# A change to a kernel

A Trainium2 kernel in Tile. Each change is traced through the code before it is run; then its result is given, and at the end why.

## The inputs

From the reference program:

~~~python
D_MODEL = 2048
BATCH = 1
SEQ = 256
DEPTH = 1
POOL_WINDOWS = (2, 4, 8, 16)
POOL_GROUPS = 4
POOL_WIDTH = D_MODEL // 2
POOL_GROUP_DIM = POOL_WIDTH // POOL_GROUPS
GLA_HEADS = 4
GLA_KEY_DIM = D_MODEL // 2
GLA_VALUE_DIM = D_MODEL
GLA_HEAD_K = GLA_KEY_DIM // GLA_HEADS
GLA_HEAD_V = GLA_VALUE_DIM // GLA_HEADS
GLA_GATE_RANK = 16
GLA_GATE_TAU = 16.0
GLA_CHUNK = 64
D_FF = -(-8 * D_MODEL // (3 * 256)) * 256
N_BRANCHES = 2
EPS = 1e-6
IN_SIZES = (POOL_WIDTH, GLA_KEY_DIM, GLA_KEY_DIM, GLA_VALUE_DIM, GLA_GATE_RANK, GLA_VALUE_DIM, N_BRANCHES * D_MODEL)
D_IN = sum(IN_SIZES)
DEPTH_2 = 2
MEM_TOKENS = 256
ROPE_THETA = 10000.0
Q_BLOCK = 128
MLA_HEADS = D_MODEL // 256
QK_NOPE_DIM = 128
QK_ROPE_DIM = 64
QK_HEAD_DIM = QK_NOPE_DIM + QK_ROPE_DIM
V_HEAD_DIM = 128
Q_LORA_RANK = D_MODEL // 4
KV_LORA_RANK = D_MODEL // 8
MLA_WIDTH = MLA_HEADS * V_HEAD_DIM
CONV_WIDTH = D_MODEL // 4
CONV_K = 3
MEM_HEADS = 4
MEM_HEAD_DIM = D_MODEL // 16
def setup_inputs(seed=0):
    out = dict(first_inputs(seed))
    for name, value in second_inputs(seed + 1).items():
        if name != "x":
            out[name + "_2"] = value
    return out
def setup_inputs(seed=0):
    import zlib
    import numpy as np
    out = dict(_drawn_inputs(seed))
    spreads = {}
    factors = {'b_branch_gates': 8.0,
     'q_norm_g_2': 8.0,
     'kv_norm_g_2': 8.0,
     'mem_norm_g_2': 8.0,
     'post_norm_g_2': 3.627}
    for name, (base, spread) in spreads.items():
        noise = np.random.default_rng([zlib.crc32(name.encode()), seed]).standard_normal(out[name].shape)
        drawn = base * np.exp(spread * noise) if base else spread * noise
        out[name] = __import__('jax').numpy.asarray(drawn.astype(out[name].dtype))
    for name, factor in factors.items():
        out[name] = (out[name] * factor).astype(out[name].dtype)
    return out
~~~

## The kernel

This version passes the check below. Parts that the changes do not touch are left out, as marked.

~~~python
from contextlib import ExitStack
import numpy as np
import concourse.bacc as bacc
import concourse.bass as bass
import concourse.tile as tile
from concourse import mybir
from concourse.bass_utils import run_bass_kernel_spmd
F32 = mybir.dt.float32
F32R = mybir.dt.float32r
I32 = mybir.dt.int32
U8 = mybir.dt.uint8
AF = mybir.ActivationFunctionType
ALU = mybir.AluOpType
AX = mybir.AxisListType
P = 128
T = 256
D = 2048
EPS = 1e-6
FF = 5632
FF_PARTS = ((0, 16), (16, 16), (32, 12))
LEVELS = (1, 2, 4, 8, 16, 32, 64)
MLA_SCALE = 192.0 ** -0.5
MEM_SCALE = 128.0 ** -0.5
LOOK = 3
SPLIT_BUFS = 5
RAW_BUFS = 3
SLOTS = 32
INV_FREQ = [float.fromhex(s) for s in (
    "0x1.0000000000000p+0 0x1.7ff2220000000p-1 0x1.1feb340000000p-1 0x1.afd1360000000p-2 "
    "0x1.43d1360000000p-2 0x1.e5a8460000000p-3 0x1.6c310e0000000p-3 0x1.111aee0000000p-3 "
    "0x1.99999a0000000p-4 0x1.33281a0000000p-4 0x1.ccab840000000p-5 0x1.59742a0000000p-5 "
    "0x1.030dc60000000p-5 0x1.84869e0000000p-6 0x1.235a720000000p-6 0x1.b4f7e40000000p-7 "
    "0x1.47ae140000000p-7 0x1.eb73600000000p-8 0x1.7089380000000p-8 0x1.145cee0000000p-8 "
    "0x1.9e7c700000000p-9 0x1.36d21a0000000p-9 0x1.d22a500000000p-10 0x1.5d931c0000000p-10 "
    "0x1.0624de0000000p-10 0x1.8929180000000p-11 0x1.26d42c0000000p-11 0x1.ba2e4a0000000p-12 "
    "0x1.4b96c00000000p-12 0x1.f1502a0000000p-13 0x1.74eea60000000p-13 0x1.17a8e40000000p-13"
).split()]
def two_pi_pieces(count):
    from fractions import Fraction
    two_pi = 2 * Fraction(31415926535897932384626433832795028841971693993751, 10 ** 49)
    out, rest = [], two_pi
    for _ in range(count):
# ... lines 43 to 54 left out
VECS = (
    [("mix_pre", 16), ("mix_post", 16), ("ffn_pre", 16), ("ffn_post", 16), ("b_gate", 8),
     ("pool_scale", 8), ("gla", 4), ("bg0", 16), ("bg1", 16)]
    + [(f"{n}{l}", w) for l in range(2) for n, w in
       (("pre", 16), ("post", 16), ("mem", 16), ("qn", 4), ("kvn", 2), ("cw0_", 4), ("cw1_", 4), ("cw2_", 4))]
)
VOFF = {}
# ... lines 62 to 65 left out
NVEC = _o
class Group:
    def __init__(self, name, kind, kt, width, n, host):
        self.name, self.kind, self.kt, self.width, self.n, self.host = name, kind, kt, width, n, host
        self.gk = min(4, kt)
        self.ng = kt // self.gk
def cols(w, spans):
    return np.concatenate([w[:, a:b] for a, b in spans], axis=1)
def plan():
    g = []
    win = lambda i: i["w_in"][0]
    gv = lambda i: np.concatenate([win(i)[:, 5120:5136], win(i)[:, 3072:5120]], axis=1)
    span = lambda o: (lambda i: [win(i)[:, o + 512 * c:o + 512 * c + 512] for c in range(4)])
    g.append(Group("p", "T", 16, 512, 2, lambda i: [win(i)[:, 512 * c:512 * c + 512] for c in range(2)]))
    g.append(Group("gv", "N", 16, 416, 4, lambda i: [gv(i)[:, 416 * c:416 * c + 416] for c in range(4)]))
    g.append(Group("gv4", "N", 16, 400, 1, lambda i: [gv(i)[:, 1664:2064]]))
    g.append(Group("wpool", "G", 4, 256, 2, lambda i: [
        np.concatenate([i["w_pool"][0, 2 * c], i["w_pool"][0, 2 * c + 1]], axis=0) for c in range(2)]))
    g.append(Group("qk", "T", 16, 512, 4, lambda i: [
        win(i)[:, o + 512 * c:o + 512 * c + 512] for c in range(2) for o in (2048, 1024)]))
    g.append(Group("bra", "T", 8, 512, 4, lambda i: [i["w_branch_a"][0][:, 512 * c:512 * c + 512] for c in range(4)]))
    g.append(Group("ga", "T", 16, 512, 4, span(7184)))
    g.append(Group("r", "T", 16, 512, 4, span(5136)))
    g.append(Group("brb", "T", 16, 512, 4, lambda i: [i["w_branch_b"][0][:, 512 * c:512 * c + 512] for c in range(4)]))
    g.append(Group("gb", "T", 16, 512, 4, span(9232)))
    g.append(Group("wout", "T", 16, 512, 4, lambda i: [i["w_out"][0][:, 512 * c:512 * c + 512] for c in range(4)]))
    mem = lambda n, l: (lambda i: [i[n][l]])
    g.append(Group("mk0", "T", 16, 512, 1, mem("w_mk_2", 0)))
    g.append(Group("mv0", "N", 16, 512, 1, mem("w_mv_2", 0)))
    for q, (t0, n) in enumerate(FF_PARTS):
        g.append(Group(f"fu{q}", "T", 16, 512, n // 2, lambda i, t0=t0, n=n: [
            np.concatenate([i["w_ffn_gate"][0][:, t * 128:t * 128 + 256], i["w_ffn_up"][0][:, t * 128:t * 128 + 256]], axis=1)
            for t in range(t0, t0 + n, 2)]))
        g.append(Group(f"fd{q}", "T", n, 512, 4, lambda i, t0=t0, n=n: [
            i["w_ffn_down"][0][t0 * 128:(t0 + n) * 128, 512 * c:512 * c + 512] for c in range(4)]))
    g.append(Group("mk1", "T", 16, 512, 1, mem("w_mk_2", 1)))
    for l in range(2):
        if l == 1:
            g.append(Group("mv1", "N", 16, 512, 1, mem("w_mv_2", 1)))
        w2 = lambda i, l=l: i["w_in_2"][l]
        uq = lambda i, l=l: i["w_uq_2"][l].reshape(512, 8, 192)
        ukv = lambda i, l=l: i["w_ukv_2"][l].reshape(256, 8, 256)
        g.append(Group(f"lat{l}", "N", 16, 416, 2, lambda i, f=w2: [f(i)[:, 0:416], f(i)[:, 416:832]]))
        g.append(Group(f"conv{l}", "T", 16, 512, 3, lambda i, f=w2: [f(i)[:, o:o + 512] for o in (1344, 1856, 832)]))
        g.append(Group(f"uqn{l}", "T", 4, 512, 2, lambda i, f=uq: [
            f(i)[:, 4 * c:4 * c + 4, :128].reshape(512, 512) for c in range(2)]))
        g.append(Group(f"uqr{l}", "N", 4, 512, 1, lambda i, f=uq: [f(i)[:, :, 128:].reshape(512, 512)]))
        g.append(Group(f"ukn{l}", "T", 2, 512, 2, lambda i, f=ukv: [
            f(i)[:, 4 * c:4 * c + 4, :128].reshape(256, 512) for c in range(2)]))
        g.append(Group(f"ukv{l}", "N", 2, 512, 2, lambda i, f=ukv: [
            f(i)[:, 4 * c:4 * c + 4, 128:].reshape(256, 512) for c in range(2)]))
        g.append(Group(f"qm{l}", "T", 16, 512, 1, lambda i, f=w2: [f(i)[:, 2368:2880]]))
        g.append(Group(f"gate{l}", "T", 16, 512, 4, lambda i, f=w2: [
            f(i)[:, 2880 + 512 * c:2880 + 512 * c + 512] for c in (2, 3, 0, 1)]))
        g.append(Group(f"wo{l}", "T", 16, 512, 4, lambda i, l=l: [
            i["w_o_2"][l][:, 512 * c:512 * c + 512] for c in range(4)]))
    return g
def pack(group, inputs):
    out = []
    for w in group.host(inputs):
        w = w.reshape(group.ng, group.gk, P, group.width)
        out.append(w.transpose(0, 2, 1, 3).reshape(group.ng, P, group.gk * group.width))
    return np.ascontiguousarray(np.concatenate(out, axis=0))
def host_arrays(inputs):
    f = {k: np.asarray(v) for k, v in inputs.items()}
    arrays = {"w_" + g.name: pack(g, f) for g in plan()}
    col = lambda v: v.reshape(-1, P).T
    src = {"mix_pre": f["norm_mix_pre"][0], "mix_post": f["norm_mix_post"][0], "ffn_pre": f["norm_ffn_pre"][0],
           "ffn_post": f["norm_ffn_post"][0], "b_gate": f["b_gate"][0], "pool_scale": f["pool_scale"][0],
           "gla": f["gla_norm"][0], "bg0": f["b_branch_gates"][0, 0], "bg1": f["b_branch_gates"][0, 1]}
    for l in range(2):
        src.update({f"pre{l}": f["pre_norm_g_2"][l], f"post{l}": f["post_norm_g_2"][l], f"mem{l}": f["mem_norm_g_2"][l],
                    f"qn{l}": f["q_norm_g_2"][l], f"kvn{l}": f["kv_norm_g_2"][l]})
        for j in range(3):
            src[f"cw{j}_{l}"] = f["conv_w_2"][l, j]
    arrays["vecs"] = np.ascontiguousarray(np.concatenate([col(src[n]) for n, _ in VECS], axis=1))
    fm = lambda a: np.ascontiguousarray(a[0].reshape(T, 4, 4, P).transpose(1, 3, 2, 0).reshape(4, P, 4 * T))
    arrays["xT"] = fm(f["x"])
    arrays["memT"] = fm(f["mem_2"])
    arrays["wgu"] = np.ascontiguousarray(f["w_gate_up"][0])
    arrays["pos"] = np.ascontiguousarray(f["positions_2"][0].reshape(2, P).T)
    arrays["c_ident"] = np.eye(P, dtype=np.float32)
    j, i = np.arange(P)[:, None], np.arange(P)[None, :]
    masks = [j == i]
# ... lines 150 to 158 left out
def strided(ap, offset, dims):
    return bass.AP(tensor=ap.tensor, offset=ap.offset + offset, ap=[list(ap.ap[0])] + [list(d) for d in dims])
class Act:
    def __init__(self, k, name, n):
        self.h = [k.newR(f"{name}h{s}") for s in range((n + 3) // 4)]
        self.l = [k.newR(f"{name}l{s}") for s in range((n + 3) // 4)]
        self.n = n
        self.ready = set()
    def hi(self, kt):
        return self.h[kt // 4][:, kt % 4, :]
    def lo(self, kt):
        return self.l[kt // 4][:, kt % 4, :]
class Kernel:
    def __init__(self, ctx, tc, ins, out, dbg=None):
        self.tc, self.nc, self.ins, self.out, self.dbg = tc, tc.nc, ins, out, dbg
        pool = lambda name, bufs, **kw: ctx.enter_context(tc.tile_pool(name=name, bufs=bufs, **kw))
# ... lines 175 to 183 left out
        self.S = {}
    def _n(self, name):
        self.uid += 1
        return f"{name}_{self.uid}"
    def newF(self, name):
        return self.slots.tile([P, 4 * T], F32, tag="slot", name=self._n(name))
    def newR(self, name):
        return self.slots.tile([P, 4, T], F32R, tag="slot", name=self._n(name))
    def aux(self, name="aux"):
        return self.pa.tile([P, 2, T], F32, tag="aux", name=self._n(name))
    def small(self, shape, tag, bufs=4, dt=F32):
        return self.sp.tile(shape, dt, tag=tag, bufs=bufs, name=self._n(tag))
    def vec(self, name, i):
        o = VOFF[name][0]
        return self.vecs[:, o + i:o + i + 1]
    def vecb(self, name, i, n):
        o = VOFF[name][0]
        return self.vecs[:, o + i:o + i + n].unsqueeze(2).to_broadcast([P, n, T])
    @staticmethod
    def f4(t):
        return t.rearrange("p (a t) -> p a t", t=T)
    @staticmethod
    def tok(ap, n):
        return ap.unsqueeze(1).to_broadcast([P, n, T])
    def show(self, name, ap):
        if self.dbg is not None:
            self.dbg(self.nc, name, ap)
    def start(self, gen):
        self.gens.append(gen)
    def advance(self):
        for g in list(self.gens):
            try:
                next(g)
            except StopIteration:
                self.gens.remove(g)
    def need(self, key):
        n = 0
        while key not in self.S:
            n += 1
            assert n < 10000, key
            self.advance()
        return self.S[key]
    def wait(self, key):
        while key not in self.S:
            yield
    def split(self, act, s, src, n=4, scale=1.0):
        nc = self.nc
        hi, lo = act.h[s][:, :n], act.l[s][:, :n]
        if scale == 1.0:
            nc.scalar.copy(hi, src)
            nc.vector.tensor_sub(lo, src, hi.bitcast(F32))
        else:
            nc.scalar.mul(hi, src, scale)
            nc.vector.scalar_tensor_tensor(lo, src, scale, hi.bitcast(F32), ALU.mult, ALU.subtract)
        act.ready.update(range(4 * s, 4 * s + n))
    def rstd(self, accs, dim, key):
        nc = self.nc
        ps = self.aux("st")
        pv = ps[:, 0, 0:2]
        for i in range(2):
            tiles = [self.f4(a)[:, g, i * P:(i + 1) * P] for a in accs for g in range(4)]
            for q, a in enumerate(tiles):
                nc.tensor.matmul(pv[:, i:i + 1], a, self.ones[:, 0:1],
                                 start=(i == 0 and q == 0), stop=(q == len(tiles) - 1), skip_group_check=True)
        ms = self.small([P, 2], "ms")
        nc.vector.tensor_scalar(ms, pv, 1.0 / dim, EPS, ALU.mult, ALU.add)
        rs = self.small([P, 2], "rs_" + key, 1)
        nc.gpsimd.tensor_tensor(rs, ms, self.mhalf, op=ALU.pow)
        dg = self.small([P, 2, P], "diag", 1)
        for i in range(2):
            nc.vector.tensor_scalar(dg[:, i], self.ident, rs[:, i:i + 1], None, ALU.mult)
        yield
        pb = self.aux("rb")
        nc.tensor.matmul(pb[:, 0], self.ones, dg.rearrange("p a b -> p (a b)"), start=True, stop=True)
        rb = self.small([P, T], "rb_" + key, 1)
        nc.scalar.copy(rb, pb[:, 0])
        return rs, rb
    def build_stream(self):
        self.subs = []
        self.granules = []
        for g in plan():
            for c in range(g.n):
                ch = {"g": g, "c": c, "ps": None, "started": set()}
                for q in range(g.ng):
# ... lines 268 to 273 left out
    def load(self, gi, parts=1):
        if gi >= len(self.granules):
            return
        gr = self.granules[gi]
        g = gr["g"]
        t = self.raw.tile([P, 4 * 512], F32, tag="raw", name=self._n("raw"))
        n = g.gk * g.width
        m = n // parts
        for q in range(parts):
            self.nc.sync.dma_start(t[:, q * m:(q + 1) * m], self.ins["w_" + g.name][gr["row"]][:, q * m:(q + 1) * m])
        gr["tile"] = t
    def do_split(self, i):
# ... lines 286 to 290 left out
        wh = self.spl.tile([P, 1024], F32R, tag="wh", name=self._n("wh"))
        wl = self.spl.tile([P, 1024], F32R, tag="wl", name=self._n("wl"))
# ... lines 293 to 297 left out
    def do_mm(self, i):
# ... lines 299 to 303 left out
        if ch["ps"] is None:
            ch["ps"] = self.pm.tile([P, 1024], F32, tag="pm", name=self._n("pm"))
# ... lines 306 to 342 left out
    def run(self):
        self.build_stream()
        self.constants()
        n = len(self.subs)
        self.begin()
        for i in range(n):
            if i + LOOK < n:
                self.do_split(i + LOOK)
            self.do_mm(i)
            self.advance()
        while self.gens:
            self.advance()
    def constants(self):
        nc, cp, ins = self.nc, self.cp, self.ins
        self.x = []
        self.vecs = cp.tile([P, NVEC], F32, name="vecs")
# ... lines 359 to 371 left out
        self.ident = cp.tile([P, P], F32, name="ident")
        nc.sync.dma_start(self.ident, ins["c_ident"])
        self.masks = cp.tile([P, (1 + len(LEVELS)) * P], U8, name="masks")
# ... lines 375 to 379 left out
        self.freq = cp.tile([P, 32], F32, name="freq")
        nc.sync.dma_start(self.freq, ins["c_freq"])
        self.pos = cp.tile([P, 2], I32, name="pos")
        nc.sync.dma_start(self.pos, ins["pos"])
        self.ones = cp.tile([P, P], F32, name="ones")
        nc.gpsimd.memset(self.ones, 1.0)
        self.mhalf = cp.tile([P, 2], F32, name="mhalf")
        nc.gpsimd.memset(self.mhalf, -0.5)
    def split_gain(self, act, kt, src, gain):
        nc = self.nc
        nc.scalar.mul(act.hi(kt), src, gain)
        nc.vector.scalar_tensor_tensor(act.lo(kt), src, gain, act.hi(kt).bitcast(F32), ALU.mult, ALU.subtract)
        act.ready.add(kt)
    def begin(self):
        nc, cp = self.nc, self.cp
        h = Act(self, "h", 16)
        self.S["h_b1"] = h
        def pair(q):
            for kt in (2 * q, 2 * q + 1):
                self.split_gain(h, kt, self.f4(self.x[kt // 4])[:, kt % 4], self.vec("mix_pre", kt))
# ... lines 400 to 402 left out
        def rest():
            for q in range(LOOK, 8):
                pair(q)
                yield
        self.start(rest())
        self.hbg = cp.tile([P, 32], F32, name="hbg")
        o = VOFF["bg0"][0]
        nc.vector.tensor_scalar(self.hbg, self.vecs[:, o:o + 32], 0.5, None, ALU.mult)
        self.hgla = cp.tile([P, 4], F32, name="hgla")
        o = VOFF["gla"][0]
        nc.vector.tensor_scalar(self.hgla, self.vecs[:, o:o + 4], 0.5, None, ALU.mult)
        self.start(self.stats_of(self.x, D, "b1", LOOK))
        self.start(self.rope_tables())
    def stats_of(self, slots, dim, key, delay=0):
        nc = self.nc
        acc = None
        for _ in range(delay):
            yield
        for s, t in enumerate(slots):
            sq = self.newF("sq")
            nc.scalar.activation(sq, t, AF.Square)
            if acc is None:
                acc = sq
            else:
                nc.vector.tensor_add(acc, acc, sq)
            yield
        rs, rb = yield from self.rstd([acc], dim, "h")
        self.S["rs_" + key], self.S["rb_" + key] = rs, rb
    def rope_tables(self):
        nc = self.nc
        for _ in range(8):
            yield
        pf = self.small([P, 2], "posf", 1)
        nc.vector.tensor_copy(pf, self.pos)
        ang = self.small([P, 2, 32], "ang", 1)
        nt = self.small([P, 2, 32], "angn", 1)
        for i in range(2):
            nc.vector.tensor_scalar(ang[:, i], self.freq, pf[:, i:i + 1], None, ALU.mult)
        magic = 12582912.0
        for e, count in ((24, 5), (12, 4), (0, 4)):
            unit = 2.0 ** e
            nc.vector.tensor_scalar(nt, ang, 1.0 / (2 * np.pi * unit), magic, ALU.mult, ALU.add)
            nc.vector.tensor_scalar(nt, nt, magic, None, ALU.subtract)
            for piece in two_pi_pieces(count):
                nc.vector.scalar_tensor_tensor(ang, nt, -piece * unit, ang, ALU.mult, ALU.add)
            yield
        nc.vector.tensor_scalar(ang, ang, 3.1415925, -3.1415925, ALU.min, ALU.max)
        sin = self.small([P, 2, 32], "sin", 1)
        cos = self.small([P, 2, 32], "cos", 1)
        nc.scalar.activation(nt, ang, AF.Abs)
        nc.scalar.activation(sin, ang, AF.Sin)
        nc.scalar.activation(cos, nt, AF.Sin, bias=float(np.pi / 2), scale=-1.0)
        self.S["rope"] = (sin, cos)
    def acts(self, name, c):
        base = name.rstrip("0123456789")
        if name in ("gv", "gv4", "p", "qk", "ga", "r", "gb"):
            return self.S["h_b1"]
        if name == "wpool":
            d = self.need(("d", c))
            return d
        if name == "bra":
            return self.S["pool"]
        if name == "brb":
            return self.S["og"]
        if name == "wout":
            return self.S["mix"]
        if base in ("mk", "mv"):
            return self.need(name[0] + "a" + name[2] + name[1])
        if base == "fu":
            return self.need("h_ffn")
        if base == "fd":
            return self.S["f" + name[2]]
        l = name[-1]
        if base in ("lat", "conv", "qm", "gate"):
            return self.need("h_l" + l)
        if base in ("uqn", "uqr"):
            return self.need("qlat" + l)
        if base in ("ukn", "ukv"):
            return self.need("kvlat" + l)
        if base == "wo":
            return self.S["y" + l]
        raise KeyError(name)
    def evac_gv(self, name, c, ps):
        nc = self.nc
        c = 4 if name == "gv4" else c
        w = 400 if c == 4 else 416
        rs = self.need("rs_b1")
        pv = ps.rearrange("p (i c) -> p i c", i=2)
        lo, hi = c * 416, c * 416 + w
        if c == 0:
            self.S["v"] = [None] * 4
            gl = self.small([P, 2, 16], "glr", 1)
            for i in range(2):
                nc.scalar.mul(gl[:, i], pv[:, i, 0:16], rs[:, i:i + 1])
            self.start(self.gate_rank(gl))
        for h in range(4):
            a, b = max(lo, 16 + 512 * h), min(hi, 16 + 512 * h + 512)
            if a >= b:
                continue
            if self.S["v"][h] is None:
                self.S["v"][h] = self.newF("v")
            v = self.S["v"][h].rearrange("p (i c) -> p i c", i=2)
            for i in range(2):
                nc.scalar.mul(v[:, i, a - 16 - 512 * h:b - 16 - 512 * h], pv[:, i, a - lo:b - lo], rs[:, i:i + 1])
    def gate_rank(self, gl):
        nc = self.nc
        yield
        ps = self.aux("glrT")
        for i in range(2):
            nc.tensor.transpose(ps[:16, 0, i * P:(i + 1) * P], gl[:, i], self.ident)
        yield
        gT = self.cp.tile([16, T], F32, name="glrT")
        nc.scalar.copy(gT, ps[:16, 0])
        self.S["glrT"] = gT
    def evac_p(self, name, c, ps):
        nc = self.nc
        p = self.newF("p")
        nc.vector.tensor_mul(self.f4(p), self.f4(ps), self.tok(self.need("rb_b1"), 4))
        self.start(self.pool_windows(c, p))
    def pool_windows(self, c, p):
        nc = self.nc
        p4 = self.f4(p)
        cnt = self.newF("count")
        nc.sync.dma_start(cnt, self.ins["c_count"][c])
        cur, step = p4, 1
        res = self.f4(self.newF("wina"))
        spare = self.f4(self.newF("winb"))
        n0 = 0
        bufs = [res, spare]
        finals = {}
        for w in (2, 4, 8, 16)[:2 * c + 2]:
            dst = bufs[0] if cur is not bufs[0] else bufs[1]
            nc.vector.tensor_add(dst[:, n0:, step:], cur[:, n0:, step:], cur[:, n0:, :T - step])
            nc.vector.tensor_copy(dst[:, n0:, :step], cur[:, n0:, :step])
            if w == (8 if c else 2):
                finals[0] = dst
                n0 = 2
            if w == (16 if c else 4):
                finals[1] = dst
            cur, step = dst, step * 2
            yield
        d = Act(self, "d", 4)
        for g in range(2):
            f = finals[g][:, 2 * g:2 * g + 2]
            nc.vector.tensor_mul(f, f, self.f4(cnt)[:, 2 * g:2 * g + 2])
            nc.vector.tensor_sub(f, f, p4[:, 2 * g:2 * g + 2])
        yield
        for g in range(2):
            f = finals[g][:, 2 * g:2 * g + 2]
            hi = d.h[0][:, 2 * g:2 * g + 2]
            nc.scalar.copy(hi, f)
            nc.vector.tensor_sub(d.l[0][:, 2 * g:2 * g + 2], f, hi.bitcast(F32))
        d.ready.update(range(4))
        self.S[("d", c)] = d
    def evac_wpool(self, name, c, ps):
        if c == 0:
            self.S["pool"] = Act(self, "pool", 8)
        a = self.S["pool"]
        for j in range(4):
            self.split_gain(a, 4 * c + j, self.f4(ps)[:, j], self.vec("pool_scale", 4 * c + j))
    def evac_qk(self, name, c, ps):
        nc = self.nc
        rb = self.need("rb_b1")
        pair = c // 2
        if c % 2 == 0:
            self.S[("kq", pair)] = None
            self.kq = [self.newF("kq").rearrange("p (q c t) -> p q c t", q=2, t=T) for _ in range(2)]
        for hh in range(2):
            src = self.f4(ps)[:, 2 * hh:2 * hh + 2]
            dst = self.kq[hh][:, c % 2]
            if c % 2 == 0:
                nc.vector.tensor_mul(dst, src, self.tok(rb, 2))
            else:
                nc.vector.scalar_tensor_tensor(dst, src, 0.0625, self.tok(rb, 2), ALU.mult, ALU.mult)
        if c % 2 == 1:
            self.start(self.gla_pair(pair, self.kq))
    def gla_pair(self, pair, kq):
        if pair:
            yield from self.wait(("o", 1))
        for hh in range(2):
            yield from self.gla_head(2 * pair + hh, kq[hh])
    def gla_head(self, h, kq):
        nc = self.nc
        gT = self.need("glrT")
        pu = self.aux("u")
        for c in range(2):
            nc.tensor.matmul(pu[:, c], self.wgu[:, (2 * h + c) * P:(2 * h + c + 1) * P], gT, start=(c == 0), stop=True,
                             skip_group_check=True)
        bf = self.newF("bf")
        bfv = bf.rearrange("p (q c t) -> p q c t", q=2, t=T)
        nc.gpsimd.memset(bfv[:, 0], 0.0)
        at = self.newF("at")
        nc.gpsimd.memset(at[:, :384], 0.0)
        yield
        e = self.newF("e")
        ev = self.f4(e)
        for c in range(2):
            b = self.vec("b_gate", 2 * h + c)
            nc.vector.tensor_scalar(bfv[:, 1, c], pu[:, c], b, 0.0, ALU.add, ALU.min)
            nc.scalar.activation(ev[:, c], pu[:, c], AF.Abs, bias=b)
        nc.scalar.activation(ev[:, 0:2], ev[:, 0:2], AF.Exp, scale=-1.0)
        nc.scalar.activation(ev[:, 0:2], ev[:, 0:2], AF.Ln, bias=1.0)
        yield
        nc.vector.tensor_sub(bfv[:, 1], bfv[:, 1], ev[:, 0:2])
        nlev = len(LEVELS) + 2
        W, PS = {}, {}
        def sel(ap, s, nb):
            return strided(ap, 0, [[2 * s, nb], [2 * T + s, 2], [1, s]])
        def prep(li):
            s = 1 << (li - 1)
            if li > 1:
                q = s // 2
                bv = strided(bf, 0, [[2 * q, T // q], [1, q]])
# ... lines 616 to 623 left out
            wv = strided(xw, 2 * T, [[2 * s, nb], [s, 2], [1, s]])
            nc.scalar.activation(xv, sel(bf, s, nb), AF.Exp, scale=1.0 / 16.0)
            nc.vector.tensor_mul(wv, xv, sel(kq, s, nb))
            W[li] = self.f4(xw)[:, 2:4]
        def products(li):
            ps = self.aux("lev")
            pv = ps.rearrange("p a t -> p (a t)").rearrange("p (a t) -> p a t", t=P)
            if li == nlev - 1:
                for c in range(2):
                    nc.tensor.matmul(pv[:, 0], W[li][:, c, :P], W[li][:, c, P:], start=(c == 0), stop=(c == 1))
            else:
                for i in range(2):
                    tk = slice(i * P, (i + 1) * P)
                    for c in range(2):
                        a = kq[:, 0, c, tk] if li == 0 else W[li][:, c, tk]
                        b = kq[:, 1, c, tk] if li == 0 else W[li][:, c, tk]
                        nc.tensor.matmul(pv[:, i], a, b, start=(i == 0 and c == 0), stop=(c == 1), skip_group_check=True)
            PS[li] = pv
            W.pop(li, None)
        atv = at[:, :384].rearrange("p (a t) -> p a t", t=P)
        def keep(li):
            pv = PS.pop(li)
            if li == nlev - 1:
                nc.vector.tensor_copy(atv[:, 1], pv[:, 0])
            else:
                m = self.masks[:, li * P:(li + 1) * P].unsqueeze(1).to_broadcast([P, 2, P])
                nc.vector.copy_predicated(strided(at, 0, [[2 * P, 2], [1, P]]), m, pv[:, 0:2])
        for st in range(nlev + 3):
            if 2 <= st < nlev + 2:
                products(st - 2)
            if 1 <= st < nlev:
                prep(st)
            if st >= 3:
                keep(st - 3)
            yield
        v = self.S["v"][h].rearrange("p (i c) -> p i c", i=2)
        o = self.newF("o")
        sq = self.newF("sq")
        o4, s4 = self.f4(o), self.f4(sq)
        for half in range(2):
            ps = self.aux("o")
            for a in range(2):
                vt = 2 * half + a
                nc.tensor.matmul(ps[:, a], v[:, 0, vt * P:(vt + 1) * P], at[:, 0:T], start=(a == 0), stop=False,
                                 skip_group_check=True)
                nc.tensor.matmul(ps[:, a, P:], v[:, 1, vt * P:(vt + 1) * P], at[:, T:T + P], start=False, stop=True,
                                 skip_group_check=True)
            yield
            nc.scalar.activation(s4[:, 2 * half:2 * half + 2], ps, AF.Square)
            g = self.hgla[:, 2 * half:2 * half + 2].unsqueeze(2).to_broadcast([P, 2, T])
            nc.vector.tensor_mul(o4[:, 2 * half:2 * half + 2], ps, g)
        yield
        _, rb = yield from self.rstd([sq], 512, "o")
        nc.vector.tensor_mul(o4, o4, self.tok(rb, 4))
        self.show(f"o{h}", o)
        self.S[("o", h)] = o
    def evac_bra(self, name, c, ps):
        if c == 0:
            self.S["ya"] = [None] * 4
        t = self.S["ya"][c] = self.newF("ya")
        self.nc.scalar.copy(t, ps)
    def evac_brb(self, name, c, ps):
        if c == 0:
            self.S["yb"] = [None] * 4
        t = self.S["yb"][c] = self.newF("yb")
        self.nc.scalar.copy(t, ps)
    def evac_r(self, name, c, ps):
# ... lines 691 to 694 left out
        nc.vector.tensor_mul(self.f4(z), self.f4(ps), self.tok(self.S["rb_b1"], 4))
        nc.scalar.activation(t, z, AF.Tanh, scale=0.5)
        yield
        nc.vector.scalar_tensor_tensor(t, t, 1.0, z, ALU.add, ALU.mult)
        yield from self.wait(("o", c))
        nc.vector.tensor_mul(t, t, self.S[("o", c)])
        yield
        self.split(self.S["og"], c, self.f4(t))
    def gate_tanh(self, c, ps, b):
        nc = self.nc
        z, t = self.newF("z"), self.newF("th")
        nc.vector.tensor_mul(self.f4(z), self.f4(ps), self.tok(self.S["rb_b1"], 4))
        for j in range(4):
            nc.scalar.activation(self.f4(t)[:, j], self.f4(z)[:, j], AF.Tanh, scale=0.5,
                                 bias=self.hbg[:, 16 * b + 4 * c + j:16 * b + 4 * c + j + 1])
        yield
        return t
    def evac_ga(self, name, c, ps):
        t = yield from self.gate_tanh(c, ps, 0)
        ya = self.S["ya"][c]
        self.nc.vector.scalar_tensor_tensor(ya, t, 1.0, ya, ALU.add, ALU.mult)
    def evac_gb(self, name, c, ps):
        nc = self.nc
        if c == 0:
            self.S["mix"] = Act(self, "mix", 16)
        t = yield from self.gate_tanh(c, ps, 1)
        nc.vector.scalar_tensor_tensor(t, t, 1.0, self.S["yb"][c], ALU.add, ALU.mult)
        yield
        nc.vector.tensor_add(t, t, self.S["ya"][c])
        yield
        self.split(self.S["mix"], c, self.f4(t), scale=0.5)
    def post(self, c, src, gain, nxt):
        nc = self.nc
        if c == 0:
            self.mg, self.acc = [], []
        sq = self.newF("sq")
        nc.scalar.activation(self.f4(sq), src, AF.Square)
# ... lines 732 to 734 left out
        if c in (1, 2):
            nc.vector.tensor_add(self.acc[0], self.acc[0], sq)
        else:
            self.acc.append(sq)
        if c == 3:
            self.start(self.finish_post(nxt))
    def finish_post(self, nxt):
        nc = self.nc
        mg, acc, x = self.mg, self.acc, self.x
        h = None
        if nxt:
            h = self.S["h_" + nxt[0]] = Act(self, "h", 16)
        yield
        _, rb = yield from self.rstd(acc, D, "post")
        if not nxt:
            for s in range(4):
                nc.vector.tensor_mul(self.f4(mg[s]), self.f4(mg[s]), self.tok(rb, 4))
                (nc.gpsimd if s in (0, 2) else nc.vector).tensor_add(x[s], x[s], mg[s])
                nc.sync.dma_start(self.out[s], x[s])
            return
        for st in range(6):
            if st < 4:
                nc.vector.tensor_mul(self.f4(mg[st]), self.f4(mg[st]), self.tok(rb, 4))
                nc.gpsimd.tensor_add(x[st], x[st], mg[st])
            if 1 <= st <= 4:
                self.gain_hi(h, st - 1, x[st - 1], nxt[1])
            if st >= 2:
                self.gain_lo(h, st - 2, x[st - 2], nxt[1])
            yield
        yield from self.stats_of(x, D, nxt[0])
    def gain_hi(self, act, s, src, gain):
        for j in range(4):
            self.nc.scalar.mul(act.hi(4 * s + j), self.f4(src)[:, j], self.vec(gain, 4 * s + j))
    def gain_lo(self, act, s, src, gain):
        for j in range(4):
            kt = 4 * s + j
            self.nc.vector.scalar_tensor_tensor(act.lo(kt), self.f4(src)[:, j], self.vec(gain, kt), act.hi(kt).bitcast(F32),
                                                ALU.mult, ALU.subtract)
            act.ready.add(kt)
    def load_x(self):
        self.x = [self.newF("x") for _ in range(4)]
        for s in range(4):
            self.nc.sync.dma_start(self.x[s], self.ins["xT"][s])
    def evac_wout(self, name, c, ps):
        if c == 0:
            self.load_x()
            self.start(self.mem_prep(0, "ma0k", "ma0v"))
        self.post(c, self.f4(ps), "mix_post", ("ffn", "ffn_pre"))
# ... lines 783 to 785 left out
        def fetch():
            s = len(raw)
            if s < 4:
                raw.append(self.newF("mem"))
                nc.sync.dma_start(raw[s], self.ins["memT"][s])
        fetch()
        fetch()
        for _ in range(4):
# ... lines 794 to 797 left out
        acc = None
# ... lines 799 to 817 left out
    def evac_mk(self, name, c, ps):
        t = self.newF("mk")
        self.nc.vector.tensor_mul(self.f4(t), self.f4(ps), self.tok(self.need("rb_mem"), 4))
        self.S[name] = self.f4(t)
        self.S.pop("ma" + name[2] + "k")
    def evac_mv(self, name, c, ps):
        rs = self.need("rs_mem")
        t = self.newF("mv")
        for i in range(2):
            self.nc.scalar.mul(t[:, 512 * i:512 * i + 512], ps[:, 512 * i:512 * i + 512], rs[:, i:i + 1])
        self.S[name] = t.rearrange("p (i c) -> p i c", i=2)
        self.S.pop("ma" + name[2] + "v")
    def evac_fu(self, name, c, ps):
        nc = self.nc
        part = int(name[2])
# ... lines 833 to 850 left out
    def evac_fd(self, name, c, ps):
        nc = self.nc
        part = int(name[2])
        if part == 0:
            if c == 0:
                self.S["dA"] = [None] * 4
# ... lines 857 to 860 left out
        nc.vector.tensor_add(t, t, ps)
        if part == 2:
            if c == 0:
                self.S.pop("f0", None)
                self.S.pop("f1", None)
                self.start(self.mem_prep(1, "ma1k"))
            self.post(c, self.f4(t), "ffn_post", ("l0", "pre0"))
    def evac_lat(self, name, c, ps):
        nc = self.nc
        l = name[-1]
        rs = self.need("rs_l" + l)
        if c == 0:
            self.ql = self.newF("ql").rearrange("p (i c) -> p i c", i=2)
            self.kl = self.newF("kl").rearrange("p (i c) -> p i c", i=2)
        for i in range(2):
            if c == 0:
                nc.scalar.mul(self.ql[:, i, 0:416], ps[:, 512 * i:512 * i + 416], rs[:, i:i + 1])
            else:
                nc.scalar.mul(self.ql[:, i, 416:512], ps[:, 512 * i:512 * i + 96], rs[:, i:i + 1])
                nc.scalar.mul(self.kl[:, i, 0:320], ps[:, 512 * i + 96:512 * i + 416], rs[:, i:i + 1])
        if c == 1:
            self.start(self.lat_norm(l, self.ql, self.kl))
            self.start(self.rope_k(l, self.kl))
    def lat_norm(self, l, ql, kl):
# ... lines 885 to 912 left out
        self.S["qlat" + l], self.S["kvlat" + l] = qa, ka
    def rotate(self, dst, src, tmp, n):
        nc = self.nc
        sin, cos = self.need("rope")
# ... lines 917 to 928 left out
        for _ in range(8):
# ... lines 930 to 969 left out
    def evac_uqn(self, name, c, ps):
        l = name[-1]
        if c == 0:
            self.S["qT" + l] = [None, None]
        t = self.S["qT" + l][c] = self.newF("qT")
        self.nc.scalar.copy(t, ps)
    def evac_ukn(self, name, c, ps):
        l = name[-1]
        if c == 0:
            self.S["kT" + l] = [None, None]
        t = self.S["kT" + l][c] = self.newF("kT")
        self.nc.scalar.copy(t, ps)
    def evac_uqr(self, name, c, ps):
        l = name[-1]
        q = self.newF("qr")
        tmp = self.newF("qrt")
        v = lambda t: t.rearrange("p (i h d) -> p i h d", i=2, d=64)
        self.rotate(v(q), v(ps), v(tmp), 8)
        self.start(self.rope_qT(l, q))
    def rope_qT(self, l, q):
        nc = self.nc
        yield
        yield
        r = self.newF("qrT")
        for a in range(2):
            ps = self.aux("qrT")
            for b in range(2):
                for i in range(2):
                    o = 512 * i + (2 * a + b) * P
                    nc.tensor.transpose(ps[:, b, i * P:(i + 1) * P], q[:, o:o + P], self.ident)
            yield
            nc.scalar.copy(self.f4(r)[:, 2 * a:2 * a + 2], ps)
        self.S["qrT" + l] = self.f4(r)
    def evac_ukv(self, name, c, ps):
        nc = self.nc
        l = name[-1]
        if c == 0:
            self.S["vN" + l] = [None, None]
        t = self.S["vN" + l][c] = self.newF("vN")
        nc.scalar.copy(t, ps)
        if c == 1:
            self.start(self.mla(l))
    def softmax_pv(self, ps, scale, v, out):
        nc = self.nc
        mx = self.small([P, 2], "mx")
        nc.vector.reduce_max(mx, ps, axis=AX.X)
        nc.vector.tensor_scalar(mx, mx, -scale, None, ALU.mult)
        pp = self.newF("prob")
        p4 = self.f4(pp)
# ... lines 1019 to 1037 left out
        nc.scalar.copy(out, po[:, 0])
    def staggered(self, gens, gap):
        active, n = [], 0
        pending = list(gens)
        while active or pending:
            if pending and n % gap == 0:
                active.append(pending.pop(0))
            n += 1
            for g in list(active):
                try:
                    next(g)
                except StopIteration:
                    active.remove(g)
            yield
    def mla(self, l):
        for key in ("qrT", "krT", "rope"):
            yield from self.wait(key + l if key != "rope" else key)
        yield from self.staggered([self.mla_head(l, h) for h in range(8)], 2)
        self.S["aout" + l] = [self.f4(t) for t in self.S["qT" + l]]
    def mla_head(self, l, h):
# ... lines 1058 to 1063 left out
        for i in range(2):
            tk = slice(i * P, (i + 1) * P)
            nc.tensor.matmul(ps[:, i], q[:, tk], k, start=(i == 0), stop=False, skip_group_check=True)
            nc.tensor.matmul(ps[:, i], qr[b:b + 64, h // 2, tk], kr[b:b + 64, :], start=False, stop=True,
                             skip_group_check=True)
        yield
        vn = self.S["vN" + l][h // 4].rearrange("p (i c) -> p i c", i=2)
        v = [vn[:, i, (h % 4) * P:(h % 4 + 1) * P] for i in range(2)]
        yield from self.softmax_pv(ps, MLA_SCALE, v, q)
    def evac_qm(self, name, c, ps):
        l = name[-1]
        t = self.newF("qm")
        self.nc.vector.tensor_mul(self.f4(t), self.f4(ps), self.tok(self.S["rb_l" + l], 4))
        self.start(self.memory(l, self.f4(t)))
    def memory(self, l, qm):
        yield from self.staggered([self.memory_head(l, h, qm[:, h]) for h in range(4)], 2)
        self.S["mixed3" + l] = qm
    def memory_head(self, l, h, q):
        nc = self.nc
        k = self.S["mk" + l][:, h]
        ps = self.aux("sc")
        for i in range(2):
            nc.tensor.matmul(ps[:, i], q[:, i * P:(i + 1) * P], k, start=(i == 0), stop=True, skip_group_check=True)
        yield
        v = [self.S["mv" + l][:, i, h * P:(h + 1) * P] for i in range(2)]
        yield from self.softmax_pv(ps, MEM_SCALE, v, q)
    def evac_gate(self, name, c, ps):
        nc = self.nc
        l = name[-1]
        part = (2, 3, 0, 1)[c]
        if c == 0:
            self.S["y" + l] = Act(self, "y", 16)
        z, t = self.newF("z"), self.newF("th")
        nc.vector.tensor_mul(self.f4(z), self.f4(ps), self.tok(self.S["rb_l" + l], 4))
        nc.scalar.activation(t, z, AF.Tanh, scale=0.5)
        yield
        nc.vector.scalar_tensor_tensor(t, t, 1.0, z, ALU.add, ALU.mult)
        key = ("aout", "aout", "mixed2", "mixed3")[part] + l
        yield from self.wait(key)
        src = self.S[key][part] if part < 2 else self.f4(self.S[key]) if part == 2 else self.S[key]
        yield
        nc.vector.tensor_mul(self.f4(t), self.f4(t), src)
        yield
        self.split(self.S["y" + l], part, self.f4(t), scale=0.5)
    def evac_wo(self, name, c, ps):
        l = name[-1]
        if c == 0 and l == "0":
            self.start(self.mem_prep(1, "ma1v"))
        self.post(c, self.f4(ps), "post" + l, ("l1", "pre1") if l == "0" else None)
def build(tc, ins, out, dbg=None):
    with ExitStack() as ctx:
        k = Kernel(ctx, tc, ins, out, dbg)
        with tc.manual_schedule():
            k.run()
def kernel(**inputs):
    arrays = host_arrays(inputs)
    nc = bacc.Bacc("TRN2", target_bir_lowering=False, num_devices=1)
    ins = {n: nc.dram_tensor(n, a.shape, mybir.dt.from_np(a.dtype), kind="ExternalInput").ap() for n, a in arrays.items()}
    out = nc.dram_tensor("outT", (4, P, 4 * T), F32, kind="ExternalOutput").ap()
    with tile.TileContext(nc) as tc:
        build(tc, ins, out)
    r = run_bass_kernel_spmd(nc, [arrays], core_ids=[0])
    y = r.results[0]["outT"]
    return np.ascontiguousarray(y.reshape(4, P, 4, T).transpose(3, 0, 2, 1).reshape(1, T, D))
~~~

## The check

Each version is built for the chip and then run in the instruction-level simulator with its race detector on. The run must end, and the outputs must be finite and agree with the reference within bounds. A version can fail by a data race, a semaphore race, a deadlock, NaN or inf, wrong values, a read of memory that it has not written, or a refusal by the build. The simulator fills memory that was never written with NaN and refuses most reads of bytes that still belong to an earlier tile. Tile gives a tile its slot at its first write; tiles of one tag take their slots in the order in which the code first writes them, while other ready work may be reordered; a deadlock over slots is found when the kernel is built.

## Change 1, to the kernel above

~~~diff
--- before.py
+++ after.py
@@ -21,7 +21,9 @@
 LEVELS = (1, 2, 4, 8, 16, 32, 64)
 MLA_SCALE = 192.0 ** -0.5
 MEM_SCALE = 128.0 ** -0.5
+GATE_ORDER = (2, 3, 0, 1)
 LOOK = 3
+GLA_GAP = 26
 SPLIT_BUFS = 5
 RAW_BUFS = 3
 SLOTS = 32
@@ -76,13 +78,14 @@
     win = lambda i: i["w_in"][0]
     gv = lambda i: np.concatenate([win(i)[:, 5120:5136], win(i)[:, 3072:5120]], axis=1)
     span = lambda o: (lambda i: [win(i)[:, o + 512 * c:o + 512 * c + 512] for c in range(4)])
+    g.append(Group("gv", "N", 16, 416, 1, lambda i: [gv(i)[:, :416]]))
+    g.append(Group("qk", "T", 16, 512, 4, lambda i: [
+        win(i)[:, o + 512 * c:o + 512 * c + 512] for c in range(2) for o in (2048, 1024)]))
     g.append(Group("p", "T", 16, 512, 2, lambda i: [win(i)[:, 512 * c:512 * c + 512] for c in range(2)]))
-    g.append(Group("gv", "N", 16, 416, 4, lambda i: [gv(i)[:, 416 * c:416 * c + 416] for c in range(4)]))
+    g.append(Group("gv1", "N", 16, 416, 3, lambda i: [gv(i)[:, 416 * c:416 * c + 416] for c in (1, 2, 3)]))
     g.append(Group("gv4", "N", 16, 400, 1, lambda i: [gv(i)[:, 1664:2064]]))
     g.append(Group("wpool", "G", 4, 256, 2, lambda i: [
         np.concatenate([i["w_pool"][0, 2 * c], i["w_pool"][0, 2 * c + 1]], axis=0) for c in range(2)]))
-    g.append(Group("qk", "T", 16, 512, 4, lambda i: [
-        win(i)[:, o + 512 * c:o + 512 * c + 512] for c in range(2) for o in (2048, 1024)]))
     g.append(Group("bra", "T", 8, 512, 4, lambda i: [i["w_branch_a"][0][:, 512 * c:512 * c + 512] for c in range(4)]))
     g.append(Group("ga", "T", 16, 512, 4, span(7184)))
     g.append(Group("r", "T", 16, 512, 4, span(5136)))
@@ -116,9 +119,10 @@
             f(i)[:, 4 * c:4 * c + 4, 128:].reshape(256, 512) for c in range(2)]))
         g.append(Group(f"qm{l}", "T", 16, 512, 1, lambda i, f=w2: [f(i)[:, 2368:2880]]))
         g.append(Group(f"gate{l}", "T", 16, 512, 4, lambda i, f=w2: [
-            f(i)[:, 2880 + 512 * c:2880 + 512 * c + 512] for c in (2, 3, 0, 1)]))
-        g.append(Group(f"wo{l}", "T", 16, 512, 4, lambda i, l=l: [
-            i["w_o_2"][l][:, 512 * c:512 * c + 512] for c in range(4)]))
+            f(i)[:, 2880 + 512 * c:2880 + 512 * c + 512] for c in GATE_ORDER]))
+        rows = lambda w: np.concatenate([w[512 * q:512 * q + 512] for q in GATE_ORDER], axis=0)
+        g.append(Group(f"wo{l}", "T", 16, 512, 4, lambda i, l=l, rows=rows: [
+            rows(i["w_o_2"][l][:, 512 * c:512 * c + 512]) for c in range(4)]))
     return g
 def pack(group, inputs):
     out = []
@@ -236,7 +240,7 @@
             nc.scalar.mul(hi, src, scale)
             nc.vector.scalar_tensor_tensor(lo, src, scale, hi.bitcast(F32), ALU.mult, ALU.subtract)
         act.ready.update(range(4 * s, 4 * s + n))
-    def rstd(self, accs, dim, key):
+    def rstd(self, accs, dim, key, urgent=False):
         nc = self.nc
         ps = self.aux("st")
         pv = ps[:, 0, 0:2]
@@ -253,8 +257,12 @@
         for i in range(2):
             nc.vector.tensor_scalar(dg[:, i], self.ident, rs[:, i:i + 1], None, ALU.mult)
         yield
+        if not urgent:
+            yield
         pb = self.aux("rb")
         nc.tensor.matmul(pb[:, 0], self.ones, dg.rearrange("p a b -> p (a b)"), start=True, stop=True)
+        if urgent:
+            return rs, pb[:, 0]
         rb = self.small([P, T], "rb_" + key, 1)
         nc.scalar.copy(rb, pb[:, 0])
         return rs, rb
@@ -426,6 +434,7 @@
             else:
                 nc.vector.tensor_add(acc, acc, sq)
             yield
+        yield
         rs, rb = yield from self.rstd([acc], dim, "h")
         self.S["rs_" + key], self.S["rb_" + key] = rs, rb
     def rope_tables(self):
@@ -455,7 +464,7 @@
         self.S["rope"] = (sin, cos)
     def acts(self, name, c):
         base = name.rstrip("0123456789")
-        if name in ("gv", "gv4", "p", "qk", "ga", "r", "gb"):
+        if name in ("gv", "gv1", "gv4", "p", "qk", "ga", "r", "gb"):
             return self.S["h_b1"]
         if name == "wpool":
             d = self.need(("d", c))
@@ -484,9 +493,10 @@
         raise KeyError(name)
     def evac_gv(self, name, c, ps):
         nc = self.nc
-        c = 4 if name == "gv4" else c
+        c += {"gv": 0, "gv1": 1, "gv4": 4}[name]
         w = 400 if c == 4 else 416
-        rs = self.need("rs_b1")
+        yield from self.wait("rs_b1")
+        rs = self.S["rs_b1"]
         pv = ps.rearrange("p (i c) -> p i c", i=2)
         lo, hi = c * 416, c * 416 + w
         if c == 0:
@@ -516,6 +526,7 @@
         self.S["glrT"] = gT
     def evac_p(self, name, c, ps):
         nc = self.nc
+        yield from self.wait("rb_b1")
         p = self.newF("p")
         nc.vector.tensor_mul(self.f4(p), self.f4(ps), self.tok(self.need("rb_b1"), 4))
         self.start(self.pool_windows(c, p))
@@ -562,7 +573,8 @@
             self.split_gain(a, 4 * c + j, self.f4(ps)[:, j], self.vec("pool_scale", 4 * c + j))
     def evac_qk(self, name, c, ps):
         nc = self.nc
-        rb = self.need("rb_b1")
+        yield from self.wait("rb_b1")
+        rb = self.S["rb_b1"]
         pair = c // 2
         if c % 2 == 0:
             self.S[("kq", pair)] = None
@@ -574,13 +586,15 @@
                 nc.vector.tensor_mul(dst, src, self.tok(rb, 2))
             else:
                 nc.vector.scalar_tensor_tensor(dst, src, 0.0625, self.tok(rb, 2), ALU.mult, ALU.mult)
-        if c % 2 == 1:
-            self.start(self.gla_pair(pair, self.kq))
-    def gla_pair(self, pair, kq):
-        if pair:
-            yield from self.wait(("o", 1))
-        for hh in range(2):
-            yield from self.gla_head(2 * pair + hh, kq[hh])
+        if c == 1:
+            self.start(self.gla(self.kq))
+        if c == 3:
+            self.S["kq23"] = self.kq
+    def gla(self, kq):
+        def head(h):
+            yield from self.gla_head(h, kq[h] if h < 2 else self.S["kq23"][h - 2])
+        yield from self.wait("glrT")
+        yield from self.staggered([head(h) for h in range(4)], GLA_GAP)
     def gla_head(self, h, kq):
         nc = self.nc
         gT = self.need("glrT")
@@ -594,16 +608,15 @@
         at = self.newF("at")
         nc.gpsimd.memset(at[:, :384], 0.0)
         yield
-        e = self.newF("e")
-        ev = self.f4(e)
+        ev = self.f4(at)[:, 2:4]
         for c in range(2):
             b = self.vec("b_gate", 2 * h + c)
             nc.vector.tensor_scalar(bfv[:, 1, c], pu[:, c], b, 0.0, ALU.add, ALU.min)
             nc.scalar.activation(ev[:, c], pu[:, c], AF.Abs, bias=b)
-        nc.scalar.activation(ev[:, 0:2], ev[:, 0:2], AF.Exp, scale=-1.0)
-        nc.scalar.activation(ev[:, 0:2], ev[:, 0:2], AF.Ln, bias=1.0)
-        yield
-        nc.vector.tensor_sub(bfv[:, 1], bfv[:, 1], ev[:, 0:2])
+        nc.scalar.activation(ev, ev, AF.Exp, scale=-1.0)
+        nc.scalar.activation(ev, ev, AF.Ln, bias=1.0)
+        yield
+        nc.vector.tensor_sub(bfv[:, 1], bfv[:, 1], ev)
         nlev = len(LEVELS) + 2
         W, PS = {}, {}
         def sel(ap, s, nb):
@@ -656,6 +669,8 @@
             if st >= 3:
                 keep(st - 3)
             yield
+            if 1 <= st < nlev:
+                yield
         v = self.S["v"][h].rearrange("p (i c) -> p i c", i=2)
         o = self.newF("o")
         sq = self.newF("sq")
@@ -745,7 +760,7 @@
         if nxt:
             h = self.S["h_" + nxt[0]] = Act(self, "h", 16)
         yield
-        _, rb = yield from self.rstd(acc, D, "post")
+        _, rb = yield from self.rstd(acc, D, "post", True)
         if not nxt:
             for s in range(4):
                 nc.vector.tensor_mul(self.f4(mg[s]), self.f4(mg[s]), self.tok(rb, 4))
@@ -868,7 +883,8 @@
     def evac_lat(self, name, c, ps):
         nc = self.nc
         l = name[-1]
-        rs = self.need("rs_l" + l)
+        yield from self.wait("rs_l" + l)
+        rs = self.S["rs_l" + l]
         if c == 0:
             self.ql = self.newF("ql").rearrange("p (i c) -> p i c", i=2)
             self.kl = self.newF("kl").rearrange("p (i c) -> p i c", i=2)
@@ -988,8 +1004,8 @@
         self.start(self.rope_qT(l, q))
     def rope_qT(self, l, q):
         nc = self.nc
-        yield
-        yield
+        for _ in range(4):
+            yield
         r = self.newF("qrT")
         for a in range(2):
             ps = self.aux("qrT")
@@ -1090,7 +1106,7 @@
     def evac_gate(self, name, c, ps):
         nc = self.nc
         l = name[-1]
-        part = (2, 3, 0, 1)[c]
+        part = GATE_ORDER[c]
         if c == 0:
             self.S["y" + l] = Act(self, "y", 16)
         z, t = self.newF("z"), self.newF("th")
@@ -1104,7 +1120,7 @@
         yield
         nc.vector.tensor_mul(self.f4(t), self.f4(t), src)
         yield
-        self.split(self.S["y" + l], part, self.f4(t), scale=0.5)
+        self.split(self.S["y" + l], c, self.f4(t), scale=0.5)
     def evac_wo(self, name, c, ps):
         l = name[-1]
         if c == 0 and l == "0":
~~~

### Trace

1. The diff, hunk by hunk.
   - Constants: `GATE_ORDER`, `GLA_GAP = 26`.
   - `plan`: `gv` shrinks to one chunk and goes first, then `qk` (4 chunks), `p` (2), a new `gv1` (3 chunks, columns 416 to 1664), `gv4`, `wpool`.
   - `plan`, gates and `wo`: `gate` uses `GATE_ORDER`; the `wo` rows are permuted in blocks of 512.
   - `rstd`: a flag `urgent`; without it, one more yield before the `pb` matmul; with it, PSUM `pb[:, 0]` (tag `aux`) is returned instead of an SBUF copy.
   - `stats_of`: one more yield.
   - `acts`, `evac_gv`: the name `gv1`, offset table for `c`, a generator wait on `rs_b1`.
   - `evac_p`, `evac_qk`: generator waits on `rb_b1`.
   - `gla` replaces `gla_pair`: four heads staggered by 26.
   - `gla_head`: `e` is gone, `ev` lies in `at`; extra yields in the level loop.
   - `finish_post` uses `urgent`; `evac_lat` waits; `rope_qT` yields four times; the gate split goes to slot `c`.

2. Gate and `wo` permutation. Gate chunk c now computes part `GATE_ORDER[c]` and writes it to Act slot c, so k-tiles 4c to 4c+3 hold that part. `rows` concatenates weight rows 512q for q in (2, 3, 0, 1), so slot 0 meets rows 1024 to 1535, which is part 2. The pairs match, and the sum over k is only reordered. The default `rows=rows` binds per layer.

3. `ev` inside `at`. `self.f4(at)[:, 2:4]` covers columns 512 to 1023. The memset covers `at[:, :384]`, and `strided(at, 0, [[2 * P, 2], [1, P]])` reaches columns 0–127 and 256–383. The later `tensor_copy` writes 128–255. None overlaps 512 onward, and `ev` is written by the Abs activations before Exp reads it.

4. `urgent` PSUM operand. Is `pb[:, 0]` legal in `nc.vector.tensor_mul(self.f4(mg[st]), self.f4(mg[st]), self.tok(rb, 4))`? The Trainium skill, page "PSUM — Partial Sum Buffer", allows a VectorE instruction one tensor input from PSUM; `mg` and the output are in SBUF. The gpsimd instructions in `finish_post` take `x` and `mg`, not `rb`. The operand is legal. It holds an `aux` slot through st = 0 to 3; the pool's count is in the omitted `__init__`, so no total can be formed.

5. `diag` with one buffer. Its write and its matmul are now two yields apart outside `urgent`. Could a second `rstd` write `diag` between them? GLA heads reach `rstd` 26 advances apart, and each takes only a few. The call in `mem_prep` is left out and gives no verdict here.

6. Waits on `rs_b1`. `stats_of` has three delay yields, four square yields, one more, then two in `rstd`, so the keys exist at roughly advance 10 to 11. A chunk of 16 k-tiles takes eight subs: `wh` holds 1024 columns, two k-tiles of 512, and `begin` prepares two k-tiles per pair over 8 pairs. `gv` therefore ends at sub 7 and its evacuation finishes near 11, before `qk` chunk 0 ends at sub 15. `gate_rank` then stores `glrT` near 14. No printed line makes these waits circular.

7. Stream positions now, one `advance` per sub in `run`: `gv` subs 0–7, `qk` 8–39, `p` 40–55, `gv1` 56–79, `gv4` 80–87. The body of `build_stream` is partly left out, but `for g in plan(): for c in range(g.n)` fixes this order.

8. Who writes `v` for head 0? `gv` chunk 0 has lo = 0, hi = 416, so for h = 0 it has a = 16, b = 416 and writes v columns 0 to 399. Columns 400 to 511 come from global chunk 1 (lo = 416, b = min(832, 528) = 528), now `gv1` chunk 0. That chunk's matmuls end at sub 63.

9. When does head 0 read `v`? `if c == 1: self.start(self.gla(self.kq))` runs at about advance 23. `gla` waits only for `glrT`, which exists, and `staggered` starts head 0 at n = 0, about advance 24.
   - 24: `pu` and memsets; 25: `ev`; 26: the subtraction and st = 0.
   - st = 1 to 8 take two advances each: 27 to 42.
   - st = 9, 10, 11: advances 43, 44, 45.
   - 46: `v = self.S["v"][h].rearrange(...)`, half 0 reads v columns 0–255.
   - 47: half 1 reads columns 256–511; vt = 3 takes `v[:, 0, 384:512]` and `v[:, 1, 384:512]`.

10. Does a line hold head 0 until advance 63? `S["v"][0]` is a tile already, so nothing fails in Python. `gla_head` waits for no key of `v`; the omitted lines 616 to 623 lie inside `prep`, a plain function called without `yield from`. A shift of two or three advances from the omitted evacuation code would not cover 16, and `need` only advances generators sooner. Before the change the whole of `gv` and `gv4` preceded `qk`, so the column order itself supplied this guarantee.

11. Does Tile repair it? It builds dependencies from accesses in traced order. The matmul at 47 depends on the writers traced so far, which cover 0 to 399; the ScalarE write of 400 to 511, traced near 63, becomes a write after that read. So the PE reads 112 columns in both token blocks that no instruction has written under this tile: fresh NaN bytes, or another tile's remains in a reused slot. It follows from the code order on every schedule.

12. Other heads. Head 1 starts near 50 and reads v at 72 to 73; its last columns (to gv 1040) come from global chunk 2, ending at sub 71, which is tight. Head 2 reads near 98 to 99, after chunk 3 ends at 79. `kq23` is set near 39 and used from about 76. These are secondary.

13. Weighing. The `aux` and `diag` lifetimes stay open only in omitted code, while head 0's read precedes the write by about 16 advances on the printed order. The forecast is a failure on reading unwritten or stale bytes of `v[0]`, columns 400 to 511; if the read were let through, NaN would be the next sign.

Verdict before the run: it reads memory that it has not written, or goes out of bounds (chance of passing: 6 in 100).

### Result

The version read memory that it had not written, or went out of bounds.

~~~text
RuntimeError: Attempt to read data for sbuf tensor v_69_455 (id: 79) accessed memory that's partially uninitialized
~~~

## Trying a fix

Steps 8 to 11 found this fault: the uninitialized part in `v_69_455` is, by that order, likely head 0's columns 400 to 511, read before `gv1` writes them. A repair can make each head wait for its own last columns; a key per head also covers head 1, which step 12 calls tight.

~~~diff
--- before.py
+++ after.py
@@ -515,4 +515,6 @@
             for i in range(2):
                 nc.scalar.mul(v[:, i, a - 16 - 512 * h:b - 16 - 512 * h], pv[:, i, a - lo:b - lo], rs[:, i:i + 1])
+            if b == 16 + 512 * h + 512:
+                self.S[("v", h)] = True
     def gate_rank(self, gl):
         nc = self.nc
@@ -672,4 +674,5 @@
             if 1 <= st < nlev:
                 yield
+        yield from self.wait(("v", h))
         v = self.S["v"][h].rearrange("p (i c) -> p i c", i=2)
         o = self.newF("o")
~~~

Each key appears only after both token blocks of a head's last columns are traced; chunk 4 ends at 2064, so head 3 gets its key too. Head 0 now reads near advance 65, holding `at` longer while head 1 runs its levels. That overlap may ask for about three `aux` tiles, and the pool's count is not printed. The `diag` uses of heads 0 and 1 stay several advances apart. A pass is likely, short of a hidden second fault. Chance of passing: 83 in 100.

The patched version passed the check.

The pass confirms that the missing order was the fault. It does not test each head's wait alone, and the patched version was not run on a chip. The name in the message gives the head: `_n` counts every name and `do_split` takes two per sub, so more than 69 names are gone before head 1's tile is first named, near sub 63. `v_69` is therefore head 0's tile. The patch cures the fault. Head 0 gives up its early output stage, about 18 advances in the traced order; its half 0 reads only columns 0 to 255, already written. Moving `gv1` ahead of `qk` in `plan` would by the same count also trace head 0's columns before their read; it was not tried. Moving it only ahead of `p` would end its first chunk at sub 47, too close to the read at 47 to rely on.

## Why change 1 failed

The deciding rule is Tile's: in straight code, as here, the waits that it adds to a read are only for writers traced before it, and here the writer of a range came after its reader. In the passing kernel no key guarded `v`; the order of the groups in `plan` did, with `gv` and `gv4` ahead of `qk`. On a chip, by the code, the matmul would use whatever bytes the slot held.

The trace in hindsight. The forecast was right, by the right cause, and steps 8 to 11 decided it.

The result settles step 10's doubt: no omitted line held head 0 back. Steps 4 and 5 rested on left-out lines about `aux` and `diag`. The patched version leaves those hunks of the change as they were and passed the same check, which speaks for them in the simulator only.

Step 12's tight margin for head 1 (read at 72, chunk 2 ending at sub 71) no longer matters to correctness in the patched version, where head 1 also waits for its key.

To carry over. When weight chunks are reordered and a consumer starts earlier, check that every column range of a tile filled by several chunks is traced as written before the read; the tile's existence in a dictionary is no such guarantee.
